# A change to a kernel

A Trainium2 kernel in raw Bass. Each change is traced through the code before it is run; then its result is given, and at the end why.

## The inputs

From the reference program:

~~~python
D_MODEL = 1024
BATCH = 1
SEQ = 512
DEPTH = 1
CHUNK = 64
Q_BLOCK = 128
FOX_HEADS = 8
FOX_HEAD_DIM = 64
FOX_WIDTH = FOX_HEADS * FOX_HEAD_DIM
GLA_HEADS = 4
GLA_KEY_DIM = 128
GLA_VAL_DIM = 256
GLA_QK_WIDTH = GLA_HEADS * GLA_KEY_DIM
GLA_V_WIDTH = GLA_HEADS * GLA_VAL_DIM
GLA_GATE_RANK = 16
GLA_GATE_TEMP = 16.0
GLA_NORM_EPS = 1e-5
PEER_HEADS = 8
PEER_N_KEYS = 128
PEER_N_EXPERTS = PEER_N_KEYS * PEER_N_KEYS
PEER_QUERY_DIM = 256
PEER_HALF = PEER_QUERY_DIM // 2
PEER_TOPK = 16
PEER_TOKEN_BLOCK = 128
ALPHA = (2.0 * DEPTH) ** 0.25
BETA = (8.0 * DEPTH) ** -0.25
LN_EPS = 1e-5
IN_SPLIT_SIZES = (FOX_WIDTH, FOX_WIDTH, FOX_WIDTH, FOX_HEADS,
                  GLA_QK_WIDTH, GLA_QK_WIDTH, GLA_V_WIDTH, GLA_V_WIDTH, GLA_GATE_RANK,
                  D_MODEL, D_MODEL)
IN_WIDTH = sum(IN_SPLIT_SIZES)
IN_SPLIT_POINTS = tuple(int(v) for v in np.cumsum(IN_SPLIT_SIZES)[:-1])
kernel_name = "hybrid_fox_gla_peer_block"
_drawn_inputs = setup_inputs
def setup_inputs(seed: int = 0) -> dict:
    key = jax.random.key(seed)
    ks = jax.random.split(key, 17)
    f32 = jnp.float32
    nrm = lambda k, shape: jax.random.normal(k, shape, f32)
    L = DEPTH
    return {
        "x": nrm(ks[0], (BATCH, SEQ, D_MODEL)),
        "w_in": nrm(ks[1], (L, D_MODEL, IN_WIDTH)) * D_MODEL ** -0.5,
        "fox_f_bias": 3.0 + 0.5 * nrm(ks[2], (L, FOX_HEADS)),
        "gla_gate_up": nrm(ks[3], (L, GLA_GATE_RANK, GLA_QK_WIDTH)) * GLA_GATE_RANK ** -0.5,
        "gla_gate_bias": 0.1 * nrm(ks[4], (L, GLA_QK_WIDTH)),
        "gla_norm_gain": 1.0 + 0.02 * nrm(ks[5], (L, GLA_HEADS, GLA_VAL_DIM)),
        "w_out_fox": nrm(ks[6], (L, FOX_WIDTH, D_MODEL)) * FOX_WIDTH ** -0.5,
        "w_out_gla": nrm(ks[7], (L, GLA_V_WIDTH, D_MODEL)) * GLA_V_WIDTH ** -0.5,
        "w_out": nrm(ks[8], (L, D_MODEL, D_MODEL)) * (D_MODEL ** -0.5 * BETA),
        "ln1_gain": 1.0 + 0.02 * nrm(ks[9], (L, D_MODEL)),
        "ln1_bias": 0.02 * nrm(ks[10], (L, D_MODEL)),
        "peer_w_query": nrm(ks[11], (L, D_MODEL, PEER_HEADS, PEER_QUERY_DIM)) * D_MODEL ** -0.5,
        "peer_sub_keys": nrm(ks[12], (L, PEER_HEADS, 2, PEER_N_KEYS, PEER_HALF)) * PEER_HALF ** -0.5,
        "peer_expert_u": nrm(ks[13], (L, PEER_N_EXPERTS, D_MODEL)) * D_MODEL ** -0.5,
        "peer_expert_v": nrm(ks[14], (L, PEER_N_EXPERTS, D_MODEL)) * BETA,
        "ln2_gain": 1.0 + 0.02 * nrm(ks[15], (L, D_MODEL)),
        "ln2_bias": 0.02 * nrm(ks[16], (L, D_MODEL)),
    }
def setup_inputs(seed=0):
    import zlib
    import numpy as np
    out = dict(_drawn_inputs(seed))
    spreads = {}
    factors = {'gla_norm_gain': 3.729, 'ln2_gain': 2.862, 'ln2_bias': 2.858}
    for name, (base, spread) in spreads.items():
        noise = np.random.default_rng([zlib.crc32(name.encode()), seed]).standard_normal(out[name].shape)
        drawn = base * np.exp(spread * noise) if base else spread * noise
        out[name] = __import__('jax').numpy.asarray(drawn.astype(out[name].dtype))
    for name, factor in factors.items():
        out[name] = (out[name] * factor).astype(out[name].dtype)
    return out
~~~

## The kernel

This version passes the check below. Parts that the changes do not touch are left out, as marked.

~~~python
from contextlib import ExitStack
import concourse.bass as bass
from concourse import mybir
ALU = mybir.AluOpType
ACT = mybir.ActivationFunctionType
AX = mybir.AxisListType
F32 = mybir.dt.float32
F32R = mybir.dt.float32r
BF16 = mybir.dt.bfloat16
U32 = mybir.dt.uint32
P = 128
D = 1024
S = 512
KC = D // P
TB = S // P
CHUNK = 64
NCH = S // CHUNK
FH, FD = 8, 64
GH, GK, GV = 4, 128, 256
# ... lines 20 to 37 left out
ND = S - P
# ... lines 39 to 59 left out
def build(nc, xT, x, mix_stream, fox_stream, small_w, fox_f_bias, gate_up, gate_bias, gla_gain,
          ln1_gain, ln1_bias, ln2_gain, ln2_bias, keysT, expert_uT, expert_v, out):
    gate_dram = nc.dram_tensor("gate_scratch", [NUNIT, P, NGB, UNIT * GB], F32, kind="Internal").ap()
    act_dram = nc.dram_tensor("activation_scratch", [NKEY, P, S], F32, kind="Internal").ap()
    with ExitStack() as ctx:
        origin = (nc.sbuf_base + 127) // 128 * 128
        ctx.enter_context(nc.sbuf_tensor("arena", [P, (411 * KIB // 2 + 128) // 4], F32))
        def at(name, shape, dt, kib):
            return nc.alloc_sbuf_tensor_at(name, shape, dt, offset=origin + int(kib * KIB))
# ... lines 69 to 71 left out
        x_hi = at("x_hi", [P, KC, S], F32R, 80)
        x_lo = at("x_lo", [P, KC, S], F32R, 96)
        Q = 112
        small_sb = at("small_sb", [P, KC, SMALL], F32, Q + 0)
        glrT = at("glrT", [GRANK + 1, S], F32, Q + 1.5)
        gate_up_sb = at("gate_up_sb", [GRANK + 1, GH * GK], F32, Q + 3.5)
        xT_raw = at("xT_raw", [P, KC, S], F32, Q + 48)
        f_hi = at("f_hi", [P, 4, S], F32R, Q + 0)
        f_lo = at("f_lo", [P, 4, S], F32R, Q + 8)
        fqT = at("fqT", [P, 4, S], F32, Q + 16)
        fkT = at("fkT", [P, 4, S], F32, Q + 24)
        fv = at("fv", [P, TB, 512], F32, Q + 32)
        kdec = at("kdec", [P, TB, 512], F32, Q + 40)
        gv = at("gv", [P, TB, D], F32, Q + 48)
        gqT = at("gqT", [P, GH, S], F32, Q + 64)
        la = at("la", [P, TB, 512], F32, Q + 72)
        probs = at("probs", [P, 4, S], F32, Q + 72)
        state = at("state", [P, 2, GH, GV], F32, Q + 16)
# ... lines 90 to 95 stand in the diff
        m_lo_parts = [at("m_lo_a", [P, 4, S], F32R, Q + 32), at("m_lo_b", [P, 4, S], F32R, Q + 80 + 3)]
        x1 = at("x1", [P, TB, D], F32, Q + 0)
        acc0 = at("acc0", [P, D], F32, Q + 16)
        ln_g1 = at("ln_g1", [P, D], F32, Q + 72)
        ln_b1 = at("ln_b1", [P, D], F32, Q + 76)
# ... lines 101 to 118 left out
        E = Q + 80
# ... lines 120 to 127 left out
        cum_hi = at("cum_hi", [FH, S], F32R, Q + 6)
        cum_lo = at("cum_lo", [FH, S], F32R, Q + 14)
        gla_gain_sb = at("gla_gain_sb", [P, D], F32, E + 3)
        cum = at("cum", [FH, S], F32, E + 7)
        logf = at("logf", [FH, S], F32, E + 9)
        logf2 = at("logf2", [FH, S], F32, E + 11)
        zero_row = at("zero_row", [FH, S], F32, Q + 72)
        tmp = at("tmp", [P, 2, S], F32, E + 9)
        pT = at("pT", [P, 2, S], F32, E + 9)
# ... lines 137 to 148 left out
        act_out = [at("act_out_a", [P, S], F32, Q + 56), at("act_out_b", [P, S], F32, Q + 58)]
# ... lines 150 to 152 left out
        etot = tiny[:, 80:112].rearrange("p (h c) -> p h c", h=GH)
# ... lines 154 to 159 left out
        sd = tiny[:, 220:224]
        f_bias = tiny[0:FH, 224:225]
        g0 = tiny[:, 64:64 + NPICK]
        token = tiny[:, 226:227]
        gsum = tiny[:, 232:240]
# ... lines 165 to 171 stand in the diff
        hi_done, split_done, quarter_used = sem("hi_done"), sem("split_done"), sem("quarter_used")
        const_made, pool_step = sem("const_made"), sem("pool_step")
        xt_in = [sem(f"xt_in{i}") for i in range(4)]
        small_in, gate_up_in, bias_in, gla_gain_in, gain_in = sem("small_in"), sem("gate_up_in"), sem("bias_in"), sem("gla_gain_in"), sem("gain_in")
        xt_hi, xt_split = sem("xt_hi"), sem("xt_split")
        sel_ready = sem("sel_ready")
# ... lines 178 to 184 stand in the diff
        rms_sqrt, silu_ready, o_gated = sem("rms_sqrt"), sem("silu_ready"), sem("o_gated")
        wout_done = sem("wout_done")
        oT_done, oT_hi, oT_split = sem("oT_done"), sem("oT_hi"), sem("oT_split")
        sig_ready, merged, m_hi_done, m_split = sem("sig_ready"), sem("merged"), sem("m_hi_done"), sem("m_split")
        x_in, ln_var, ln_sqrt, x1_ready, acc_ready = sem("x_in"), sem("ln_var"), sem("ln_sqrt"), sem("x1_ready"), sem("acc_ready")
        x1T_done, x1T_hi, x1T_split = sem("x1T_done"), sem("x1T_hi"), sem("x1T_split")
        q_evac, keys_in = sem("q_evac"), sem("keys_in")
        sc_done, sc_evac = sem("sc_done"), sem("sc_evac")
        best_ready, gate_exp, picks_ready, picks_turned = sem("best_ready"), sem("gate_exp"), sem("picks_ready"), sem("picks_turned")
        picks_evac, parts_ready, eidx_ready = sem("picks_evac"), sem("parts_ready"), sem("eidx_ready")
        gathered = [sem(f"gathered{i}") for i in range(GATHER)]
        act_got = [sem(f"act_got{i}") for i in range(NPICK // CHUNK_PICKS)]
        picked, value_split = sem("picked"), sem("value_split")
        oh_made, oh_ready, gm_done, gm_evac = sem("oh_made"), sem("oh_ready"), sem("gm_done"), sem("gm_evac")
        gm_written = [sem("gm_written_a"), sem("gm_written_b")]
        act_written = [sem("act_written_a"), sem("act_written_b")]
        gates_in = [sem("gates_in_a"), sem("gates_in_b")]
        act_in = [sem("act_in_a"), sem("act_in_b")]
        gelu_done, wt_mul, wt_hi_done, wt_done = sem("gelu_done"), sem("wt_mul"), sem("wt_hi_done"), sem("wt_done")
        ffn_done = sem("ffn_done")
        ln2_in, ln2_var, ln2_sqrt, y_ready, y_out = sem("ln2_in"), sem("ln2_var"), sem("ln2_sqrt"), sem("y_ready"), sem("y_out")
        act_step, dve_step = sem("act_step"), sem("dve_step")
        n_proj = 9 * 4
        first_merge = n_proj
        first_wout = first_merge + 4 * KC
        first_query = first_wout + 8
        first_expert = first_query + HP
        first_value = first_expert + NKEY
# ... lines 213 to 219 stand in the diff
            used = 0
            for h in range(halves):
                name, r = FILL[h // 2]
                if name == "gq":
                    used += h % 2
# ... lines 225 to 230 stand in the diff
            else:
                by_column = name in ("fq", "fk", "gq")
                eng.wait_ge(quarter_used, 4 * STREAMED.index(name) + (r + 1 if by_column else 4))
        def wait_split(eng, n):
            tile = n - first_expert
            if on_vector(tile):
                eng.wait_ge(value_split, sum(on_vector(k) for k in range(tile + 1)))
            else:
                eng.wait_ge(split_done, n + 1 - sum(on_vector(k) for k in range(tile + 1)))
        block = ctx.enter_context(nc.Block())
        @block.sync
        def _(sp):
# ... lines 243 to 251 left out
            for n in range(first_expert):
# ... lines 253 to 255 left out
                if first_merge <= n < first_wout and (n - first_merge) % 4 == 3:
                    load(n, fox_stream[(n - first_merge) // 4], 512)
# ... lines 258 to 269 left out
        def _(pool):
# ... lines 271 to 283 left out
            step(nc.gpsimd.affine_select(out=ident[:], in_=ident[:], compare_op=ALU.not_equal, fill=1.0, base=0,
                                         pattern=[[-1, P]], channel_multiplier=1))
            step(nc.gpsimd.affine_select(out=ident_b[:], in_=ident_b[:], compare_op=ALU.not_equal, fill=1.0, base=0,
                                         pattern=[[-1, P]], channel_multiplier=1))
            step(nc.gpsimd.affine_select(out=mask_b[:], in_=mask_b[:], compare_op=ALU.is_ge, fill=NEG, base=0,
                                         pattern=[[-1, P]], channel_multiplier=1))
            step(nc.gpsimd.affine_select(out=later[:], in_=later[:], compare_op=ALU.is_ge, fill=0.0, base=-1,
                                         pattern=[[-1, P]], channel_multiplier=1))
            step(nc.gpsimd.memset(later[CHUNK:P, 0:CHUNK], 0.0))
            step(nc.gpsimd.memset(chunk_ind[0:CHUNK, 0:1], 1.0))
            step(nc.gpsimd.memset(chunk_ind[CHUNK:P, 1:2], 1.0))
            step(nc.gpsimd.affine_select(out=head_sel_raw[:], in_=head_sel_raw[:], compare_op=ALU.not_equal, fill=-1.0, base=0,
# ... lines 296 to 304 left out
            for n in range(first_expert):
                fox = first_merge <= n < first_wout and (n - first_merge) % 4 == 3
                split_low(n, n % RING, 512 if fox else QW)
            acts = act_dram.rearrange("i j (t o) -> (i j t) o", o=1)
            rows = expert_v.rearrange("e p c -> (e p) c")
# ... lines 310 to 313 left out
            def gather_row(k):
                if k >= GATHER:
                    pool.wait_ge(picked, k - GATHER + 1)
                nc.gpsimd.indirect_dma_start(out=gat[:, k % GATHER, :], out_offset=None, in_=rows,
# ... lines 318 to 338 left out
        def _(pe):
            mm, tr = nc.tensor.matmul, nc.tensor.transpose
            def mm3(dst, l_hi, l_lo, r_hi, r_lo, first, last):
                mm(dst, l_lo, r_hi, start=first, stop=False)
                mm(dst, l_hi, r_lo, start=False, stop=False)
                return mm(dst, l_hi, r_hi, start=False, stop=last)
            quarter = [0]
            def columns(dst, a_hi, a_lo, kc=KC):
                n = quarter[0]
                pe.wait_ge(split_done, n + 1)
                s = n % RING
                for k in range(kc):
                    c = slice(k * P, (k + 1) * P)
                    ins = mm3(dst, w_hi[:, s, c], w_lo[:, s, c], a_hi[:, k, :], a_lo[:, k, :], k == 0, k == kc - 1)
                quarter[0] += 1
                return ins.then_inc(quarter_used, 1)
            def rows(dsts, a_hi, a_lo):
                for q in range(4):
                    n = quarter[0]
                    pe.wait_ge(split_done, n + 1)
                    s = n % RING
                    for kk in range(2):
                        k = 2 * q + kk
                        c = slice(kk * 512, kk * 512 + 512)
                        for t in range(TB):
                            r = slice(t * P, (t + 1) * P)
                            ins = mm3(dsts[t][:], a_hi[:, k, r], a_lo[:, k, r], w_hi[:, s, c], w_lo[:, s, c],
                                      k == 0, k == KC - 1)
                    ins.then_inc(quarter_used, 1)
                    quarter[0] += 1
                return ins
            pe.wait_ge(small_in, 16)
            for k in range(KC):
                if k % 2 == 0:
                    pe.wait_ge(xt_in[k // 2], 16)
                ins = mm(bank[7][0:SMALL, :], small_sb[:, k, :], xT_raw[:, k, :], start=(k == 0), stop=(k == KC - 1))
            ins.then_inc(small_done, 1)
            for u, name in enumerate(PT_UNITS):
                b = bank[4 * (u % 2):4 * (u % 2) + 4]
                if u == 0:
                    pe.wait_ge(xt_split, KC)
# ... lines 380 to 384 left out
                if name in ("fq", "fk", "gq"):
                    for c in range(4):
                        columns(b[c][:], x_hi, x_lo)
                elif name == "z":
                    pe.wait_ge(gate_up_in, 32)
                    for t in range(TB):
                        mm(b[t][:], glrT[:, t * P:(t + 1) * P], gate_up_sb[:], start=True, stop=True).then_inc(aux_done, 1)
                elif name == "sfx":
                    pe.wait_ge(la_ready, TB)
                    pe.wait_ge(const_made, 1)
                    for t in range(TB):
                        mm(b[t][:], later[:], la[:, t, :], start=True, stop=True).then_inc(aux_done, 1)
                elif name == "tot":
                    for h in range(GH):
                        for t in range(TB):
                            ins = mm(b[h][:, 2 * t:2 * t + 2], la[:, t, h * GK:(h + 1) * GK], chunk_ind,
                                     start=True, stop=True)
                        ins.then_inc(aux_done, 1)
# ... lines 403 to 420 stand in the diff
                        if k == 0:
                            pe.wait_ge(split_done, n + 1)
                        c = slice(k * P, (k + 1) * P)
                        ins = mm3(dst[:], w_hi[:, n % RING, c], w_lo[:, n % RING, c], x_hi[:, k, :], x_lo[:, k, :],
                                  k == 0, k == KC - 1)
                        if k == KC - 1:
                            ins.then_inc(quarter_used, 1)
                    else:
                        n = 4 * STREAMED.index(name) + k // 2
                        if r == 0 and k % 2 == 0:
                            pe.wait_ge(split_done, n + 1)
                        c, t = slice(k % 2 * 512, k % 2 * 512 + 512), slice(r * P, (r + 1) * P)
                        ins = mm3(dst[:], x_hi[:, k, t], x_lo[:, k, t], w_hi[:, n % RING, c], w_lo[:, n % RING, c],
# ... lines 434 to 442 stand in the diff
                    pe.wait_ge(sel_ready, 1)
                if i < NS:
                    h, qb = divmod(i, TB)
                    p0, c = place(h)
                    w = (qb + 1) * P
# ... lines 448 to 450 left out
                    mm(L[:, 0:w], fqT[p0:p0 + 64, c, qb * P:w], fkT[p0:p0 + 64, c, 0:w], start=True, stop=False)
                    mm(L[:, qb * P:w], ident_b[:], mask_b[:], start=False, stop=False)
                    mm(L[:, 0:w], head_sel[:, h, :], cum_lo[:, 0:w], start=False, stop=False)
                    mm(L[:, 0:w], head_sel[:, h, :], cum_hi[:, 0:w], start=False, stop=True).then_inc(fox_logits, 1)
                if 3 <= i < NS + 3:
# ... lines 456 to 463 left out
                if i >= 4:
                    s = i - 4
                    h, qb = divmod(s, TB)
                    p0, c = place(h)
                    pe.wait_ge(fox_pT, s + 1)
                    if h % 2 == 0 and qb == 0 and c >= 2:
                        pe.wait_ge(fox_split, c - 1)
                    for kb in range(qb + 1):
# ... lines 472 to 490 stand in the diff
                        t, p0 = r // 2, CHUNK * (r % 2)
# ... lines 492 to 502 stand in the diff
                for t in range(TB):
                    ins = tr(bank[v][:, t * P:(t + 1) * P], o[:, t, v * P:(v + 1) * P], ident[:])
                ins.then_inc(oT_done, 1)
            for d in range(KC):
                b = bank[4 * (d % 2):4 * (d % 2) + 4]
# ... lines 508 to 511 left out
                columns(b[0][:], x_hi, x_lo)
                columns(b[1][:], x_hi, x_lo)
                if d == 0:
                    pe.wait_ge(oT_split, KC)
# ... lines 516 to 524 left out
            pe.wait_ge(merged, KC - 1)
            for t in range(TB):
                r = slice(t * P, (t + 1) * P)
                for half in range(2):
                    for k in range(KC):
# ... lines 530 to 534 left out
                        ins = mm3(bank[2 * t + half][:], m_hi[:, k, r], m_lo_parts[k // 4][:, k % 4, r],
                                  w_hi[:, n % RING, c], w_lo[:, n % RING, c], k == 0, k == KC - 1)
                        if t == TB - 1 and k % 2 == 1:
                            ins.then_inc(quarter_used, 1)
                        elif k == KC - 1:
# ... lines 540 to 543 left out
            quarter[0] += 8
            pe.wait_ge(x1T_split, 2 * TB)
            for c in range(HP):
                if c >= 4:
                    pe.wait_ge(q_evac, c - 3)
                columns(bank[4 + c % 4][:], x_hi, x_lo)
            pe.wait_ge(q_evac, HP)
            pe.wait_ge(keys_in, 16)
            def key_scores(t):
                for g in range(4):
                    if t >= 1:
                        pe.wait_ge(sc_evac, 4 * (t - 1) + g + 1)
                    for j in range(4):
                        hp = 4 * g + j
                        ins = mm(bank[4 + g][:, j * P:(j + 1) * P], qT[:, t, hp, :], keys[:, hp, :],
                                 start=True, stop=True)
                    ins.then_inc(sc_done, 1)
            def score_tile(tile):
# ... lines 562 to 566 left out
                for c in range(KC):
                    w = slice(c * P, (c + 1) * P)
                    ins = mm3(bank[tile % 2][:], w_hi[:, s, w], w_lo[:, s, w], x_hi[:, c, :], x_lo[:, c, :],
                              c == 0, c == KC - 1)
                ins.then_inc(quarter_used, 1)
# ... lines 572 to 579 left out
            def gate_group(g):
# ... lines 581 to 583 left out
                for j in range(GT):
                    dst = bank[4 + g % 4][:, j * P:(j + 1) * P]
                    for part in (2, 1, 0):
                        ins = mm(dst, oh_j[:, g % 2, j // 2, :, j % 2], oh_gate[:, g % 2, part, j // 2, :, j % 2],
# ... lines 588 to 606 left out
            for v in range(NKEY - TAIL_TILES):
# ... lines 608 to 612 left out
                ins.then_inc(quarter_used, 1)
# ... lines 614 to 622 left out
        def _(sc):
# ... lines 624 to 630 left out
            def round_quarter(n, slot, width, land, free):
                sc.wait_ge(landed[slot % STAGE], land)
                if free is not None:
                    sc.wait_ge(quarter_used, free)
                act_f(w_hi[:, slot, 0:width], stage[:, slot % STAGE, 0:width], ACT.Copy).then_inc(hi_done, 1)
            def ahead(n):
                for m in range(next_hi[0], n + 1):
                    fox = first_merge <= m < first_wout and (m - first_merge) % 4 == 3
                    round_quarter(m, m % RING, 512 if fox else QW, 16 * (m // STAGE + 1),
                                  m - RING + 1 if m >= RING else None)
                next_hi[0] = max(next_hi[0], n + 1)
# ... lines 642 to 645 left out
            for k in range(KC):
                if k % 2 == 0:
                    sc.wait_ge(xt_in[k // 2], 16)
                if k == 4:
                    ahead(0)
                act_f(x_hi[:, k, :], xT_raw[:, k, :], ACT.Copy).then_inc(xt_hi, 1)
            ahead(3)
            sc.wait_ge(const_made, 1)
            sc.wait_ge(small_done, 1)
            act_f(glrT[0:GRANK, :], bank[7][32:32 + GRANK, :], ACT.Copy).then_inc(glr_ready, 1)
# ... lines 656 to 658 left out
            step(act_f(logf2[:], logf2[:], ACT.Exp, scale=-1.0))
            act_f(logf2[:], logf2[:], ACT.Ln, bias=1.0).then_inc(ff_ready, 1)
            act_f(head_sel[:], head_sel_raw[:], ACT.Copy).then_inc(sel_ready, 1)
            for u, name in enumerate(PT_UNITS):
                for r in range(4):
                    b = bank[4 * (u % 2) + r]
                    seen = 4 * sum(x not in AUX for x in PT_UNITS[:u])
                    ahead(seen + 5 + (r if name in ("fq", "fk") else 0 if name in AUX else 3))
                    wait_product(sc, name, r)
                    if name == "fq":
                        if r == 0:
                            sc.wait_ge(xt_split, KC)
                        act_f(fqT[:, r, :], b[:], ACT.Copy, scale=FD ** -0.5).then_inc(proj_evac, 1)
                    elif name == "fk":
                        act_f(fkT[:, r, :], b[:], ACT.Copy).then_inc(proj_evac, 1)
                    elif name == "fv":
                        act_f(fv[:, r, :], b[:], ACT.Copy).then_inc(proj_evac, 1)
                    elif name == "z":
# ... lines 677 to 680 left out
                        step(act_f(la[:, r, :], b[:], ACT.Copy))
                        step(act_f(tmp[:, r % 2, :], la[:, r, :], ACT.Abs))
                        step(act_f(tmp[:, r % 2, :], tmp[:, r % 2, :], ACT.Exp, scale=-1.0))
                        act_f(tmp[:, r % 2, :], tmp[:, r % 2, :], ACT.Ln, bias=1.0).then_inc(proj_evac, 1)
                    elif name == "sfx":
                        if r == 0:
                            sc.wait_ge(la_ready, TB)
                        act_f(kdec[:, r, :], b[:], ACT.Exp, scale=1.0 / GATE_TEMP).then_inc(proj_evac, 1)
                    elif name == "tot":
                        act_f(etot[:, r, :], b[:, 0:NCH], ACT.Exp, scale=1.0 / GATE_TEMP).then_inc(proj_evac, 1)
# ... lines 691 to 705 stand in the diff
                    sc.wait_ge(fox_max, i + 1)
                    if i >= 4:
                        sc.wait_ge(fox_turned, i - 3)
                    act_f(probs[:, i % 4, 0:w], fox_bank[i % 2][:, 0:w], ACT.Exp, bias=negmax[:, i:i + 1],
                          accum_out=psums[:, i:i + 1]).then_inc(fox_exp, 1)
                if 3 <= i < NS + 3:
                    s = i - 3
                    w = (s % TB + 1) * P
                    sc.wait_ge(fox_turned, s + 1)
# ... lines 715 to 734 stand in the diff
                                    accum_out=ss[:, 4 * t + 2 * half + j:4 * t + 2 * half + j + 1])
# ... lines 736 to 747 stand in the diff
            def round_merged(d):
                sc.wait_ge(merged, d + 1)
                act_f(m_hi[:, d, :], sig_b[:, d % 2, :], ACT.Copy).then_inc(m_hi_done, 1)
            for d in range(KC):
                b = bank[4 * (d % 2):4 * (d % 2) + 4]
                if d >= 2:
                    sc.wait_ge(merged, d - 1)
                ahead(first_merge + 4 * d + 5)
                sc.wait_ge(quarter_used, first_merge + 4 * d + 1)
# ... lines 757 to 759 left out
                ahead(first_merge + 4 * d + 7)
                if d >= 2:
                    sc.wait_ge(m_split, d - 1)
                sc.wait_ge(quarter_used, first_merge + 4 * d + 2)
                act_f(sig_b[:, d % 2, :], b[1][:], ACT.Sigmoid).then_inc(sig_ready, 1)
            sc.wait_ge(quarter_used, first_wout)
            sc.dma_start(x1[:], x.rearrange("(t p) d -> p t d", p=P)).then_inc(x_in, 16)
            ahead(first_wout + 7)
            round_merged(KC - 1)
            sc.dma_start(keys[:], keysT).then_inc(keys_in, 16)
            sc.wait_ge(m_split, KC)
            sc.dma_start(ln_g1[:], ln1_gain.broadcast_to([P, D])).then_inc(gain_in, 16)
            sc.dma_start(ln_b1[:], ln1_bias.broadcast_to([P, D])).then_inc(gain_in, 16)
            def round_x1(t):
                for half in range(2):
                    sc.wait_ge(x1T_done, 2 * t + half + 1)
                    act_f(x_hi[:, 4 * half:4 * half + 4, t * P:(t + 1) * P],
                          bank[2 * t + half][:].rearrange("p (k t) -> p k t", k=4), ACT.Copy).then_inc(x1T_hi, 1)
# ... lines 778 to 782 left out
            ahead(first_query + 1)
            round_x1(TB - 1)
            for c in range(HP):
                ahead(first_query + c + 5)
                sc.wait_ge(quarter_used, first_query + c + 1)
                act_f(qT[:, :, c, :], bank[4 + c % 4][:].rearrange("p (t n) -> p t n", t=TB), ACT.Copy).then_inc(q_evac, 1)
                if c == 0:
                    act_f(acc0[:], x1[:, 0, :], ACT.Copy, scale=ALPHA).then_inc(acc_ready, 1)
            for t in range(TB):
                for g in range(4):
                    sc.wait_ge(sc_done, 4 * t + g + 1)
                    act_f(score[t][:, 4 * g:4 * g + 4, :],
                          bank[4 + g][:].rearrange("p (a n) -> p a n", a=4), ACT.Copy).then_inc(sc_evac, 1)
# ... lines 796 to 798 left out
            def evac_picks(t):
                r = slice((t - 1) * P, t * P)
                sc.wait_ge(picks_turned, t)
                act_f(pick_keys[:, :, r], bank[2][:, 0:2 * P].rearrange("p (a t) -> p a t", a=2), ACT.Copy)
                act_f(gate_parts[:, 0, r], bank[2][:, 2 * P:3 * P], ACT.Copy).then_inc(picks_evac, 1)
            def gelu_tile(t):
                sc.wait_ge(quarter_used, first_expert + t + 1)
# ... lines 806 to 811 left out
            def evac_group(g):
# ... lines 813 to 816 left out
                act_f(gstage[b % 2][:, :, GT * j:GT * j + GT],
                      bank[4 + g % 4][:].rearrange("p (t i) -> p i t", t=GT), ACT.Copy).then_inc(gm_evac, 1)
# ... lines 819 to 822 left out
            def load_unit(u):
# ... lines 824 to 827 left out
                sc.dma_start(act[:, u % 2], act_dram[UNIT * u:UNIT * u + UNIT, :, P:S].rearrange("c p t -> p c t")
                             ).then_inc(act_in[u % 2], 16)
            def round_weight(v):
                sc.wait_ge(wt_mul, v + 1)
                if v >= WT:
                    sc.wait_ge(quarter_used, first_value + v - WT + 1)
                act_f(wt_hi[:, v % WT, :], act[:, v // UNIT % 2, v % UNIT, :], ACT.Copy).then_inc(wt_hi_done, 1)
            last_group_tile = FIRST_GATE + GATE_SPAN - 1
            for t in range(NKEY):
# ... lines 837 to 841 left out
                ahead(first_expert + t + 4)
# ... lines 843 to 855 left out
            for v in range(1, NKEY):
                round_weight(v)
                if v + 3 < NKEY:
                    ahead(first_value + v + 3)
# ... lines 860 to 871 left out
        def _(dve):
# ... lines 873 to 878 left out
            for k in range(KC):
                dve.wait_ge(xt_hi, k + 1)
                v.tensor_tensor(x_lo[:, k, :], xT_raw[:, k, :], x_hi[:, k, :], ALU.subtract).then_inc(xt_split, 1)
# ... lines 882 to 887 left out
            for r in range(TB):
                dve.wait_ge(proj_evac, 8 + r + 1)
                v.scalar_tensor_tensor(out=la[:, r, :], in0=la[:, r, :], scalar=0.0, in1=tmp[:, r % 2, :],
                                       op0=ALU.min, op1=ALU.subtract).then_inc(la_ready, 1)
            NS = FH * TB
            for i in range(NS + 5):
                if i < NS:
# ... lines 895 to 905 stand in the diff
                    dve.wait_ge(fox_exp, s + 1)
                    step(v.reciprocal(recips[:, s:s + 1], psums[:, s:s + 1]))
                    v.tensor_scalar(probs[:, s % 4, 0:w], probs[:, s % 4, 0:w], recips[:, s:s + 1], None,
                                    ALU.mult).then_inc(fox_norm, 1)
                if i >= 5 and (i - 5) % 8 == 7:
                    c = (i - 5) // 8
                    dve.wait_ge(fox_hi, c + 1)
# ... lines 913 to 927 stand in the diff
            dve.wait_ge(gla_gain_in, 16)
            for t in range(TB):
                for h in range(GH):
                    c = slice(h * GV, (h + 1) * GV)
                    ins = v.scalar_tensor_tensor(out=o[:, t, c], in0=o[:, t, c], scalar=rs[:, 4 * t + h:4 * t + h + 1],
# ... lines 933 to 942 stand in the diff
            def split_merged(d):
                dve.wait_ge(m_hi_done, d + 1)
                v.tensor_tensor(m_lo_parts[d // 4][:, d % 4, :], sig_b[:, d % 2, :], m_hi[:, d, :],
                                ALU.subtract).then_inc(m_split, 1)
            for d in range(KC):
                b = bank[4 * (d % 2):4 * (d % 2) + 4]
                dve.wait_ge(sig_ready, 2 * d + 2)
                dve.wait_ge(quarter_used, first_merge + 4 * d + 4)
                v.tensor_tensor(sig_a[:, d % 2, :], sig_a[:, d % 2, :], b[3][:], ALU.mult)
                step(v.tensor_tensor(sig_b[:, d % 2, :], sig_b[:, d % 2, :], b[2][:], ALU.mult))
# ... lines 953 to 955 left out
            split_merged(KC - 1)
# ... lines 957 to 961 left out
            def norm_apply(src, t, gain, bias, var, sqrt, done):
                dve.wait_ge(var, t + 1)
                v.scalar_tensor_tensor(out=src, in0=src, scalar=mv[:, t, 0:1], in1=gain[:],
                                       op0=ALU.subtract, op1=ALU.mult)
                dve.wait_ge(sqrt, t + 1)
                step(v.reciprocal(sd[:, t:t + 1], sd[:, t:t + 1]))
                v.scalar_tensor_tensor(out=src, in0=src, scalar=sd[:, t:t + 1], in1=bias[:],
                                       op0=ALU.mult, op1=ALU.add).then_inc(done, 1)
            def split_x1(t):
                for half in range(2):
                    dve.wait_ge(x1T_hi, 2 * t + half + 1)
                    k = slice(4 * half, 4 * half + 4)
                    v.tensor_tensor(x_lo[:, k, t * P:(t + 1) * P], bank[2 * t + half][:].rearrange("p (k t) -> p k t", k=4),
                                    x_hi[:, k, t * P:(t + 1) * P], ALU.subtract).then_inc(x1T_split, 1)
            dve.wait_ge(x_in, 16)
            dve.wait_ge(gain_in, 32)
            for t in range(TB):
                for half in range(2):
                    if t < TB - 1:
                        dve.wait_ge(wout_done, 2 * t + half + 1)
                    else:
                        dve.wait_ge(quarter_used, first_wout + 4 * half + 4)
                    c = slice(half * 512, half * 512 + 512)
                    ins = v.scalar_tensor_tensor(out=x1[:, t, c], in0=x1[:, t, c], scalar=ALPHA, in1=bank[2 * t + half][:],
                                                 op0=ALU.mult, op1=ALU.add)
# ... lines 987 to 994 left out
            def add_pick(k):
# ... lines 996 to 998 left out
                v.scalar_tensor_tensor(out=acc0[:], in0=gat[:, k % GATHER, :], scalar=weight[:, k:k + 1], in1=acc0[:],
                                       op0=ALU.mult, op1=ALU.add).then_inc(picked, 1)
            def weigh_picks(c):
                r = slice(c * CHUNK_PICKS, (c + 1) * CHUNK_PICKS)
                dve.wait_ge(act_got[c], 16 * CHUNK_PICKS)
                step(v.tensor_tensor(weight[:, r], weight[:, r], g0[:, r], ALU.mult))
# ... lines 1005 to 1034 left out
            def decode(t):
# ... lines 1036 to 1040 left out
                for a in range(2):
# ... lines 1042 to 1044 left out
                    ins = v.tensor_tensor(eq, eq, ti[:, :, a, :].unsqueeze(2).broadcast_to(square), ALU.mult)
# ... lines 1046 to 1048 left out
            def finish_gates(t):
# ... lines 1050 to 1054 left out
                if t == 0:
                    step(v.tensor_tensor(g0.rearrange("p (h k) -> p h k", h=PH), gx, share, ALU.mult))
                else:
                    v.tensor_tensor(gx, gx, share, ALU.mult).then_inc(picks_ready, 1)
# ... lines 1059 to 1067 left out
            step(v.scalar_tensor_tensor(out=spare[:], in0=ijg[:, 0, 0, :], scalar=float(NKEY), in1=ijg[:, 0, 1, :],
                                        op0=ALU.mult, op1=ALU.add))
            v.tensor_copy(eidx[:], spare[:])
            step(v.tensor_scalar(spare[:], spare[:], float(S), None, ALU.mult))
# ... lines 1072 to 1086 left out
            def one_hots(g):
# ... lines 1088 to 1093 left out
                for part in range(3):
                    ins = v.tensor_tensor(oh_gate[:, g % 2, part], oh_i[:, g % 2],
                                          by_pair(gate_parts[:, part, tok]), ALU.mult)
# ... lines 1097 to 1101 left out
            def weigh(w):
# ... lines 1103 to 1107 left out
                v.tensor_tensor(a, a, gates[:, u % 2, :, k, :], ALU.mult).then_inc(wt_mul, 1)
# ... lines 1109 to 1139 left out
            for t in range(1, TB):
                for half in range(2):
                    c = slice(half * 512, half * 512 + 512)
                    dve.wait_ge(ffn_done, 2 * (t - 1) + half + 1)
                    ins = v.scalar_tensor_tensor(out=x1[:, t, c], in0=x1[:, t, c], scalar=ALPHA, in1=bank[2 * t + half][:],
                                                 op0=ALU.mult, op1=ALU.add)
# ... lines 1146 to 1148 left out
def kernel(**inputs):
# ... lines 1150 to 1156 left out
    widths = [512, 512, 512, FH, GH * GK, GH * GK, D, D, GRANK, D, D]
    at = [sum(widths[:i]) for i in range(len(widths))]
    fq, fk, fv, ff, gq, gk, gv, gg, glr, mga, mgb = [w_in[:, a:a + n] for a, n in zip(at, widths)]
# ... lines 1160 to 1162 left out
    def rows(w, half, q):
        return w[2 * P * q:2 * P * (q + 1), 512 * half:512 * half + 512].reshape(2, P, 512).transpose(1, 0, 2).reshape(P, 1024)
    quarters = [columns(fq, c) for c in range(4)] + [columns(fk, c) for c in range(4)]
    quarters += [rows(fv, 0, q) for q in range(4)] + [rows(gk, 0, q) for q in range(4)]
    quarters += [columns(gq, c) for c in range(4)]
    quarters += [rows(w, half, q) for w in (gv, gg) for half in range(2) for q in range(4)]
    w_gla, w_fox, w_out = of("w_out_gla"), of("w_out_fox"), of("w_out")
    for d in range(D // P):
        quarters += [columns(mga, d), columns(mgb, d), columns(w_gla, d)]
    quarters += [rows(w_out, half, q) for half in range(2) for q in range(4)]
    w_query = of("peer_w_query").reshape(D, HP * P)
    quarters += [columns(w_query, c) for c in range(HP)]
    arrays = {
        "xT": x.reshape(S, KC, P).transpose(2, 1, 0),
        "x": x.reshape(S, D),
        "mix_stream": np.stack(quarters),
        "fox_stream": np.stack([columns(w_fox, d) for d in range(D // P)]),
        "small_w": np.concatenate([ff, ff, ff, ff, glr], axis=1).reshape(KC, P, SMALL).transpose(1, 0, 2),
# ... lines 1181 to 1187 left out
        "expert_uT": of("peer_expert_u").reshape(NKEY, NKEY, KC, P).transpose(0, 3, 2, 1).reshape(NKEY, P, D),
# ... lines 1189 to 1194 left out
    out = nc.dram_tensor("out_0", (S, D), F32, kind="ExternalOutput").ap()
    build(nc, out=out, **args)
    r = run_bass_kernel_spmd(nc, [{f"in_{k}": a for k, a in arrays.items()}], core_ids=[0])
    return r.results[0]["out_0"].reshape(1, S, D)
~~~

## The check

Each version is built for the chip and then run in the instruction-level simulator with its race detector on. The run must end, and the outputs must be finite and agree with the reference within bounds. A version can fail by a data race, a semaphore race, a deadlock, NaN or inf, wrong values, a read of memory that it has not written, or a refusal by the build. The simulator fills memory that was never written with NaN and refuses most reads of bytes that still belong to an earlier tile. The race detector takes semaphore waits and drains, with what follows from them, as order. Queue order serves between TensorE's matmuls and transposes, except in the row-tile case below; on another engine it does not order a compute instruction's write after an earlier compute instruction's read, whatever the distance. It also counts as data races, when nothing orders them, two engines on one PSUM bank and 32-partition quadrant, reads included; two matmuls from different row tiles of one tiling mode into one bank and quadrant; and two Pool instructions in which different Q7 cores both read or both write the same 16 partitions, the cores being counted from each operand's start partition. A wait on an engine's compute instruction covers its earlier compute instructions. Most reads of SBUF or PSUM bytes last written under another tensor's name are refused, padding included.

## Change 1, to the kernel above

~~~diff
--- before.py
+++ after.py
@@ -90,6 +90,7 @@
         o = at("o", [P, TB, D], F32, Q + 24)
         o_hi = at("o_hi", [P, KC, S], F32R, Q + 40)
         o_lo = at("o_lo", [P, KC, S], F32R, Q + 56)
+        silu_a = at("silu_a", [P, TB, S], F32, Q + 72)
         sig_a = at("sig_a", [P, 2, S], F32, Q + 72)
         sig_b = at("sig_b", [P, 2, S], F32, Q + 76)
         m_hi = at("m_hi", [P, KC, S], F32R, Q + 16)
@@ -165,7 +166,8 @@
         grec = tiny[:, 240:248]
         bank = [ctx.enter_context(nc.psum_tensor(f"bank{i}", [P, 512], F32)) for i in range(8)]
         fox_bank = [bank[0], bank[1]]
-        fill_bank = [bank[2], bank[7]]
+        fill_bank = [bank[2 if p % 2 == 0 else 7] for p in range(5 * TB)] + [bank[4], bank[5], bank[7], bank[6]]
+        o_bank = [[bank[4], bank[5]], [bank[6], bank[3]]]
         def sem(name):
             return ctx.enter_context(nc.semaphore(name))
         landed = [sem(f"landed{i}") for i in range(STAGE)]
@@ -178,7 +180,7 @@
         small_done, glr_ready, ff_ready, cum_ready = sem("small_done"), sem("glr_ready"), sem("ff_ready"), sem("cum_ready")
         aux_done, proj_evac = sem("aux_done"), sem("proj_evac")
         la_ready, kdec_ready = sem("la_ready"), sem("kdec_ready")
-        fill_evac = sem("fill_evac")
+        fill_done, fill_evac = sem("fill_done"), sem("fill_evac")
         fox_logits, fox_max, fox_exp, fox_norm = sem("fox_logits"), sem("fox_max"), sem("fox_exp"), sem("fox_norm")
         fox_turned, fox_pT, fox_pv, fox_hi, fox_split = sem("fox_turned"), sem("fox_pT"), sem("fox_pv"), sem("fox_hi"), sem("fox_split")
         kv_done, state_done, o_read, o_evac = sem("kv_done"), sem("state_done"), sem("o_read"), sem("o_evac")
@@ -213,7 +215,8 @@
         PT_UNITS = ["fq", "fk", "z", "fv", "sfx", "tot"]
         AUX = ["z", "sfx", "tot"]
         FILL = [("gk", r) for r in range(TB)] + [("gq", r) for r in range(TB)]
-        FILL += [("gv0", r) for r in range(TB)] + [("gv1", r) for r in range(TB)]
+        FILL += [(name, r) for name in ("gv0", "gv1", "gg0", "gg1") for r in range(TB)]
+        FILL_LAG = 2
         STREAMED = ["fq", "fk", "fv", "gk", "gq", "gv0", "gv1", "gg0", "gg1"]
         first_fill = 4 * STREAMED.index("gk")
         def fill_quarters_used(halves):
@@ -225,6 +228,14 @@
                 elif r == TB - 1:
                     used += 2
             return used
+        def wait_fill(eng, p):
+            name, r = FILL[p]
+            if name == "gq":
+                eng.wait_ge(quarter_used, first_fill + 4 + r + 1)
+            elif r == TB - 1:
+                eng.wait_ge(quarter_used, 4 * STREAMED.index(name) + 4)
+            else:
+                eng.wait_ge(fill_done, sum(q != "gq" and rr < TB - 1 for q, rr in FILL[:p + 1]))
         def wait_product(eng, name, r):
             if name in AUX:
                 eng.wait_ge(aux_done, 4 * AUX.index(name) + r + 1)
@@ -403,18 +414,22 @@
                 else:
                     rows(b, x_hi, x_lo)
             NS = FH * TB
-            assert len(FILL) * 2 == NS
+            assert 8 * TB == NS
             pe.wait_ge(proj_evac, 4 * PT_UNITS.index("sfx") + 3)
             def place(h):
                 return 64 * (h % 2), h // 2
             def fill(i):
                 p, half = divmod(i, 2)
                 name, r = FILL[p]
-                dst = fill_bank[p % 2]
+                dst = fill_bank[p]
                 if half == 0 and 2 <= p < 2 + TB:
                     pe.wait_ge(kdec_ready, p - 1)
-                elif half == 0 and p >= 2 + TB:
+                elif half == 0 and 2 + TB <= p < 5 * TB:
                     pe.wait_ge(fill_evac, p - 1 - TB)
+                elif half == 0 and p == 5 * TB + 2:
+                    pe.wait_ge(fill_evac, 4 * TB)
+                elif half == 0 and p >= 5 * TB:
+                    pe.wait_ge(o_evac, TB if p == 5 * TB + 3 else TB - 1)
                 for k in range(4 * half, 4 * half + 4):
                     if name == "gq":
                         n = first_fill + 4 + r
@@ -434,9 +449,11 @@
                                   k == 0, k == KC - 1)
                         if r == TB - 1 and k % 2 == 1:
                             ins.then_inc(quarter_used, 1)
+                        elif r < TB - 1 and k == KC - 1:
+                            ins.then_inc(fill_done, 1)
             for i in range(NS + 4):
-                if i < NS:
-                    fill(i)
+                if FILL_LAG <= i < NS + FILL_LAG:
+                    fill(i - FILL_LAG)
                 if i == 0:
                     pe.wait_ge(proj_evac, 4 * len(PT_UNITS))
                     pe.wait_ge(cum_ready, 1)
@@ -472,19 +489,21 @@
                         ins = mm(bank[5 + c % 2][p0:p0 + 64, qb * P:(qb + 1) * P], fv[:, kb, h * FD:(h + 1) * FD],
                                  pT[:, s % 2, kb * P:(kb + 1) * P], start=(kb == 0), stop=(kb == qb))
                     ins.then_inc(fox_pv, 1)
-            quarter[0] += 16
-            pe.wait_ge(fill_evac, 3 * TB)
             pe.wait_ge(kdec_ready, TB)
             pe.wait_ge(fox_pT, NS)
             for c in range(NCH + 1):
                 if c == 1:
                     pe.wait_ge(fox_split, 4)
+                if c < NCH:
+                    fill(NS + c)
                 for h in range(GH):
                     if c < NCH:
                         t, p0 = c // 2, CHUNK * (c % 2)
+                        if c == 0:
+                            pe.wait_ge(fill_evac, 3 * TB)
                         if c >= 1:
                             pe.wait_ge(state_done, 4 * (c - 1) + h + 1)
-                        mm(bank[h][:, 0:GV], kdec[p0:p0 + CHUNK, t, h * GK:(h + 1) * GK],
+                        mm(bank[h // 2][:, (h % 2) * GV:(h % 2 + 1) * GV], kdec[p0:p0 + CHUNK, t, h * GK:(h + 1) * GK],
                            gv[p0:p0 + CHUNK, t, h * GV:(h + 1) * GV], start=True, stop=True).then_inc(kv_done, 1)
                     if c >= 1:
                         r = c - 1
@@ -492,11 +511,11 @@
                         if r % 2 == 0 and t >= 2 and h == 0:
                             pe.wait_ge(o_evac, t - 1)
                         pe.wait_ge(state_done, 4 * r + h + 1)
-                        mm(bank[4 + 2 * (t % 2) + h // 2][p0:p0 + CHUNK, (h % 2) * GV:(h % 2 + 1) * GV],
+                        mm(o_bank[t % 2][h // 2][p0:p0 + CHUNK, (h % 2) * GV:(h % 2 + 1) * GV],
                            gqT[:, h, r * CHUNK:(r + 1) * CHUNK], state[:, r % 2, h, :], start=True, stop=True).then_inc(o_read, 1)
-            rows(bank[0:4], x_hi, x_lo)
-            pe.wait_ge(o_evac, TB)
-            rows(bank[4:8], x_hi, x_lo)
+            for i in range(2 * 5 * TB, 2 * len(FILL)):
+                fill(i)
+            quarter[0] += 24
             for v in range(KC):
                 if v % 4 == 0:
                     pe.wait_ge(o_gated, v + 4)
@@ -691,15 +710,16 @@
             NS = FH * TB
             def evac_fill(p):
                 name, r = FILL[p]
-                b = fill_bank[p % 2]
-                sc.wait_ge(fox_logits, 2 * p + 2)
+                wait_fill(sc, p)
                 if name == "gq":
-                    act_f(gqT[:, r, :], b[:], ACT.Copy, scale=GK ** -0.5).then_inc(fill_evac, 1)
+                    act_f(gqT[:, r, :], fill_bank[p][:], ACT.Copy, scale=GK ** -0.5).then_inc(fill_evac, 1)
+                elif name == "gg0":
+                    act_f(silu_a[:, r, :], fill_bank[p][:], ACT.Silu).then_inc(fill_evac, 1)
                 else:
                     c = 512 * (name == "gv1")
                     if p == 2 * TB:
                         sc.wait_ge(xt_split, KC)
-                    act_f(gv[:, r, c:c + 512], b[:], ACT.Copy).then_inc(fill_evac, 1)
+                    act_f(gv[:, r, c:c + 512], fill_bank[p][:], ACT.Copy).then_inc(fill_evac, 1)
             for i in range(NS + 5):
                 if i < NS:
                     w = (i % TB + 1) * P
@@ -715,20 +735,23 @@
                     if s >= 2:
                         sc.wait_ge(fox_pv, s - 1)
                     act_f(pT[:, s % 2, 0:w], bank[3 + s % 2][:, 0:w], ACT.Copy).then_inc(fox_pT, 1)
-                if i % 2 == 0 and TB <= i // 2 - 1 < len(FILL):
-                    evac_fill(i // 2 - 1)
-                ahead(first_fill + fill_quarters_used(min(max(i - 1, 0), NS)) + 7)
+                done = i - FILL_LAG
+                if done % 2 == 0 and TB <= done // 2 - 1 < 4 * TB:
+                    evac_fill(done // 2 - 1)
+                ahead(first_fill + fill_quarters_used(min(max(done, 0), NS)) + 7)
                 if i >= 5 and (i - 5) % 8 == 7:
                     c = (i - 5) // 8
                     sc.wait_ge(fox_pv, i - 4)
                     act_f(f_hi[:, c, :], bank[5 + c % 2][:], ACT.Copy).then_inc(fox_hi, 1)
             sc.dma_start(gla_gain_sb[:], gla_gain.broadcast_to([P, D])).then_inc(gla_gain_in, 16)
             for t in range(TB):
+                ahead(first_fill + fill_quarters_used(NS + 2 * t + 1) + 7)
+                evac_fill(4 * TB + t)
                 sc.wait_ge(o_read, 8 * (t + 1))
                 if t >= 1:
                     sc.wait_ge(o_evac, t)
                 for half in range(2):
-                    b = bank[4 + 2 * (t % 2) + half]
+                    b = o_bank[t % 2][half]
                     act_f(o[:, t, half * 512:half * 512 + 512], b[:], ACT.Copy)
                     for j in range(2):
                         ins = act_f(tmp[:, half, j * GV:(j + 1) * GV], b[:, j * GV:(j + 1) * GV], ACT.Square,
@@ -736,12 +759,13 @@
                 ins.then_inc(o_evac, 1)
             sc.wait_ge(o_evac, TB)
             act_f(rs, ss, ACT.Sqrt, bias=eps_col, scale=1.0 / GV).then_inc(rms_sqrt, 1)
-            for r in range(8):
-                ahead(first_merge - 8 + 8 + 4 * (r // 4))
-                wait_product(sc, f"gg{r // 4}", r % 4)
+            for r in range(TB):
+                p = 5 * TB + r
+                ahead(first_fill + fill_quarters_used(2 * p + 2) + 7)
+                wait_fill(sc, p)
                 if r >= 2:
-                    sc.wait_ge(o_gated, r - 1)
-                act_f(tmp[:, r % 2, :], bank[r][:], ACT.Silu).then_inc(silu_ready, 1)
+                    sc.wait_ge(o_gated, TB + r - 1)
+                act_f(tmp[:, r % 2, :], fill_bank[p][:], ACT.Silu).then_inc(silu_ready, 1)
             for v in range(KC):
                 sc.wait_ge(oT_done, v + 1)
                 act_f(o_hi[:, v, :], bank[v][:], ACT.Copy).then_inc(oT_hi, 1)
@@ -895,11 +919,12 @@
                     w = (i % TB + 1) * P
                     dve.wait_ge(fox_logits, i + 1)
                     v.tensor_reduce(negmax[:, i:i + 1], fox_bank[i % 2][:, 0:w], AX.X, ALU.max, negate=True).then_inc(fox_max, 1)
-                if i % 2 == 0 and 0 <= i // 2 - 1 < TB:
-                    r = i // 2 - 1
+                done = i - FILL_LAG
+                if done % 2 == 0 and 0 <= done // 2 - 1 < TB:
+                    r = done // 2 - 1
                     dve.wait_ge(proj_evac, 4 * PT_UNITS.index("sfx") + r + 1)
-                    dve.wait_ge(fox_logits, 2 * r + 2)
-                    v.tensor_tensor(kdec[:, r, :], fill_bank[r % 2][:], kdec[:, r, :], ALU.mult).then_inc(kdec_ready, 1)
+                    wait_fill(dve, r)
+                    v.tensor_tensor(kdec[:, r, :], fill_bank[r][:], kdec[:, r, :], ALU.mult).then_inc(kdec_ready, 1)
                 if 1 <= i < NS + 1:
                     s = i - 1
                     w = (s % TB + 1) * P
@@ -913,15 +938,16 @@
                     v.tensor_tensor(f_lo[:, c, :], bank[5 + c % 2][:], f_hi[:, c, :], ALU.subtract).then_inc(fox_split, 1)
             for c in range(NCH):
                 for h in range(GH):
+                    kv = bank[h // 2][:, (h % 2) * GV:(h % 2 + 1) * GV]
                     dve.wait_ge(kv_done, 4 * c + h + 1)
                     if c >= 2:
                         dve.wait_ge(o_read, 4 * (c - 2) + h + 1)
                     if c == 0:
-                        v.tensor_copy(state[:, 0, h, :], bank[h][:, 0:GV]).then_inc(state_done, 1)
+                        v.tensor_copy(state[:, 0, h, :], kv).then_inc(state_done, 1)
                     else:
                         dve.wait_ge(state_done, 4 * (c - 1) + h + 1)
                         v.scalar_tensor_tensor(out=state[:, c % 2, h, :], in0=state[:, 1 - c % 2, h, :],
-                                               scalar=etot[:, h, c:c + 1], in1=bank[h][:, 0:GV],
+                                               scalar=etot[:, h, c:c + 1], in1=kv,
                                                op0=ALU.mult, op1=ALU.add).then_inc(state_done, 1)
             dve.wait_ge(rms_sqrt, 1)
             step(v.reciprocal(rs, rs))
@@ -933,10 +959,15 @@
                                                  in1=gla_gain_sb[:, c], op0=ALU.mult, op1=ALU.mult)
             step(ins)
             for r in range(8):
-                dve.wait_ge(silu_ready, r + 1)
                 half, t = divmod(r, TB)
                 c = slice(half * 512, half * 512 + 512)
-                v.tensor_tensor(o[:, t, c], o[:, t, c], tmp[:, r % 2, :], ALU.mult).then_inc(o_gated, 1)
+                if half == 0:
+                    dve.wait_ge(fill_evac, 3 * TB + t + 1)
+                    gate = silu_a[:, t, :]
+                else:
+                    dve.wait_ge(silu_ready, t + 1)
+                    gate = tmp[:, t % 2, :]
+                v.tensor_tensor(o[:, t, c], o[:, t, c], gate, ALU.mult).then_inc(o_gated, 1)
             for k in range(KC):
                 dve.wait_ge(oT_hi, k + 1)
                 v.tensor_tensor(o_lo[:, k, :], bank[k][:], o_hi[:, k, :], ALU.subtract).then_inc(oT_split, 1)
~~~

### Trace

**Step 1. Hunks in order.**
- New `silu_a` [P,4,512] f32 at Q+72, 8 KiB.
- `fill_bank` becomes a list: p 0..19 alternate banks 2 and 7, p 20..23 use banks 4, 5, 7, 6. `o_bank` is [[4,5],[6,3]].
- New semaphore `fill_done`.
- `FILL` grows to 24 entries (gg0 at p 16..19, gg1 at p 20..23); `FILL_LAG = 2`.
- New `wait_fill`, on `quarter_used` or `fill_done`.
- PE `fill`: assert changed; new bank-free waits on `fill_evac` and `o_evac`; `fill_done` increments; fills lag by 2.
- PE GLA loop: `fill(32+c)` added; kv moves from `bank[h][:, 0:GV]` to half of `bank[h // 2]`; o uses `o_bank`; the two `rows` calls are replaced by `fill(40..47)`; `quarter[0] += 24`.
- Scalar: `evac_fill` uses `wait_fill`, Silu into `silu_a`; lagged evacuation; o evacuation from `o_bank`; gg1 Silu into `tmp`.
- Vector: kdec multiply lagged; state update reads the half bank `kv`; gating reads `silu_a` or `tmp`.

**Step 2. Counts.** `8 * TB` = 32 = `NS`, so the assert holds. Fills now cover gk, gq, gv0, gv1, gg0, gg1: 24 quarters, equal to the old 16 + 4 + 4. `first_fill` = 12, and 12 + 24 = 36 = `n_proj`.

**Step 3. `wait_fill`.**
- `fill_done` rises once for each non-gq product with r < 3, on the k = 7 matmul. p=0 needs 1, p=2 needs 3, p=8 needs 4, p=16 needs 10, p=22 needs 15. The sum formula gives those values.
- p=3 waits `quarter_used` ≥ 16: gk r=3 increments at k = 1, 3, 5, 7 take 12 to 16.
- p=4 (gq, r=0) waits 17. p=23 waits 36.
- Only TensorE increments either semaphore, and the Trainium skill, TensorE: Matmul & The Clock Gate, states that matmuls complete in program order. Each value names one matmul.

**Step 4. Fill bank reuse.**
- p=2..5 wait `kdec_ready` ≥ p−1, the vector read of p−2 in the same bank.
- `fill_evac` counts from p=4. For p=6 the wait is 1, the evacuation of p=4. For p=19 it is 14, the evacuation of p=17 in bank 7.
- p=22 (bank 7) waits 16, the evacuation of p=19.
- p=20, 21 (banks 4, 5) wait `o_evac` ≥ 3: t=2 is the last user of `o_bank[0]`. p=23 (bank 6) waits 4, covering t=3.
All of these close on the quoted waits.

**Step 5. Does the lagged loop stall?** PE runs `fill(i-2)` for i = 2..33, halves 0..31. Scalar evacuates p at i = 2p+4 (p=4 at i=12, p=15 at i=34); p finishes on PE at i = 2p+3. PE needs that evacuation at the start of p+2, i = 2p+6. Scalar at i = 2p+4 needs `fox_max` 2p+5 and `fox_turned` 2p+2, all issued by PE at i ≤ 2p+4. No cycle appears. In the GLA loop p=16 fills at c=0,1. p=18 at c=4 waits for evacuation 16, which scalar does before t=0. p=19 at c=6 waits for evacuation 17, which follows `o_read` ≥ 8, issued by c=2. The `ahead` bound depends on lines 225 to 227 of `fill_quarters_used`, only partly printed.

**Step 6. `silu_a` over `probs`.** Both sit at Q+72. The first write is `evac_fill(16)`, after scalar's `sc.wait_ge(fox_turned, s + 1)` for s=31. That wait covers the PE reads of `probs`; the transposes themselves are in lines left out. Vector reads `silu_a[:, t]` after `fill_evac` ≥ 13+t, which is the increment of p = 16+t, written under the same name. Closed.

**Step 7. `o_bank[1][1]` = bank 3.** Bank 3 held the turned probabilities; `pe.wait_ge(fox_pT, NS)` precedes the GLA loop. t=3 reuses it after `o_evac` ≥ 2. The o matmuls use `start=True, stop=True` as single writes, so cleared bits harm nothing, and scalar reads only after `o_read` ≥ 8(t+1). Closed.

**Step 8. The kv banks: are heads h and h+1 kept apart in time?** Heads 0 and 1 now share bank 0, columns 0:256 and 256:512; heads 2 and 3 share bank 1. The output has M = GK = 128 partitions, all four quadrants.
- PE, c=0, h=0: waits `fill_evac` ≥ 12, writes `bank[0][:, 0:256]`, `kv_done` = 1.
- Vector, c=0, h=0: `dve.wait_ge(kv_done, 1)`, then `v.tensor_copy(state[:, 0, 0, :], kv)` reads `bank[0][:, 0:256]`, then `state_done` = 1.
- PE, c=0, h=1: the only wait is `fill_evac` ≥ 12, already met; `if c >= 1` skips the `state_done` wait, and no o matmul is issued at c=0. It writes `bank[0][:, 256:512]`.
- The vector read is ordered after the h=0 matmul only. It neither waits for `kv_done` 2 nor is waited on by the h=1 matmul.

Two engines touch bank 0 in the same quadrants with nothing between them. The Trainium skill, PSUM — Partial Sum Buffer, states that such a pair collides even on disjoint columns of the bank, and the check counts it as a data race. The old code gave each head its own bank, so the pair did not exist. The same happens for h=2, 3 in bank 1.

**Step 9. Later chunks.** At c=1, h=0 PE waits `state_done` ≥ 1, the read of head 0 only, then writes `bank[0][:, 0:256]` while vector may be reading `bank[0][:, 256:512]` for c=0, h=1 (`state_done` 2). At c=7, h=2 the wait is 27, while the read giving 28 is of bank 1. The conflict repeats on every chunk.

**Step 10. Remaining places.** The gg1 Silu writes `tmp[:, r % 2]` after `sc.wait_ge(o_evac, TB)`, and for r=2 waits `o_gated` ≥ 5, the vector read at r=4 of `tmp[:, 0]`. The transposes into `bank[v]` wait `o_gated` ≥ 4 for banks 0..3 and ≥ 8 for banks 4..7; 8 follows `silu_ready` 4, the last read of bank 6. Banks 0 and 1 are free because PE waited `state_done` 32 at c=8. All new operands are SBUF or PSUM reads legal for scalar and vector.

**Step 11. Weighing.** Counts, fill banks, `silu_a` and `o_bank` close on printed waits, and no stall is visible before the GLA loop. The first fault is step 8: the h=1 kv matmul into bank 0 against the vector copy of head 0 from bank 0 at c=0, unordered on every schedule. The forecast is a PSUM bank conflict reported as a data race.

Verdict before the run: it fails with a data race (chance of passing: 3 in 100).

### Result

The version failed with a data race.

~~~text
PsumBankConflict: PSUM bank conflict (core 0): DVE READ(bank0) and the earlier PE WRITE(bank0) both use PSUM bank 0, partitions 0-31, and nothing orders them: the earlier instruction is PE instruction #1006 and engine DVE is only synchronized with PE instructions through #1005.
Prior Instruction I-3428 :  PE Matmult wait:S[fill_evac]>=12 out=[dt.float32@bank0_set+256:[[512, 128], [1, 256]]] in=[dt.float32@gv_64_set+256:[[4096, 64], [1, 256]], dt.float32@kdec_63_set+128:[[2048, 64], [1, 128]]] start_tensor_calc=True stop_tensor_calc=True tile_size=(64, 128) tile_position=(0, 0)  update:S[kv_done]++1
Current Instruction I-15754 : DVE TensorCopy wait:S[kv_done]>=1 out=[dt.float32@state_68_set:[[2048, 128], [1, 256]]] in=[dt.float32@bank0_set:[[512, 128], [1, 256]]]  update:S[state_done]++1
~~~

## Trying a fix

Steps 8 and 9 found this: the PE write at `bank0_set+256` is head 1, the DVE read after `kv_done` 1 is head 0. A repair can order whole head pairs both ways: vector waits for both matmuls, and the next chunk's matmuls wait for both reads.

~~~diff
--- before.py
+++ after.py
@@ -503,5 +503,5 @@
                             pe.wait_ge(fill_evac, 3 * TB)
                         if c >= 1:
-                            pe.wait_ge(state_done, 4 * (c - 1) + h + 1)
+                            pe.wait_ge(state_done, 4 * (c - 1) + h // 2 * 2 + 2)
                         mm(bank[h // 2][:, (h % 2) * GV:(h % 2 + 1) * GV], kdec[p0:p0 + CHUNK, t, h * GK:(h + 1) * GK],
                            gv[p0:p0 + CHUNK, t, h * GV:(h + 1) * GV], start=True, stop=True).then_inc(kv_done, 1)
@@ -940,5 +940,5 @@
                 for h in range(GH):
                     kv = bank[h // 2][:, (h % 2) * GV:(h % 2 + 1) * GV]
-                    dve.wait_ge(kv_done, 4 * c + h + 1)
+                    dve.wait_ge(kv_done, 4 * c + h // 2 * 2 + 2)
                     if c >= 2:
                         dve.wait_ge(o_read, 4 * (c - 2) + h + 1)
~~~

Each vector read now follows both kv matmuls of its bank, and the next write follows both reads, which also orders the row tiles of alternate chunks. The new risk is a stall: before the second kv matmul of a pair, TensorE needs only the previous chunk's states, so no cycle forms. Banks 2 to 7 close on the printed waits. What remains is a fault hidden behind this one, perhaps in left-out lines of the ring accounting. Chance of passing: 87 in 100.

The patched version passed the check.

The run confirms that ordering each head pair both ways removes the conflict; the patched version was not run on a chip. The patch cures the fault and keeps the packed banks. It gives up the overlap of head h's copy with head h+1's matmul, for even h. The forecast's "TensorE needs only the previous chunk's states" is false: `fill(NS + c)` has its own waits before the first pair, and `pe.wait_ge(o_evac, t - 1)` can come between the two matmuls of heads 0 and 1. That wait closes no cycle, since all that it needs of TensorE, fills and o products, is issued before it. The forecast's "Banks 2 to 7 close on the printed waits" says too much: lines 456 to 463 and 508 to 511, which hold part of the code around the turned probabilities and the merge, are left out.

## Why change 1 failed

The deciding rule is that two engines on one PSUM bank and 32-partition quadrant must be ordered. The Trainium skill, PSUM — Partial Sum Buffer, says that disjoint columns still collide, raising `PSUM_COLLISION`, and that colliding reads mostly return wrong data. A run on a chip could therefore give wrong results whenever the two accesses overlap (not run). Before the change each head had its own `bank[h]`.

The trace in hindsight. The forecast of the trace was right, and step 8 decided it. Two remarks in step 5 are false, though the verdict does not rest on them: lines 225 to 227 of `fill_quarters_used` are printed in full as context of the diff, and `fox_max` is raised by the vector `tensor_reduce` that reads the logits, not by PE. Step 9's repeat of the conflict at c ≥ 1 was not reached by the failing run, but it follows from the printed waits; the patched version orders those chunks through its `state_done` wait. Step 9 missed a second fault at the same place: the c=1, h=0 matmul, from the row tile at partition 64, writes bank 0 with only `state_done` 1 behind it, which does not cover the c=0, h=1 matmul from the row tile at partition 0 into the same bank and quadrants. Queue order does not serve across row tiles of one tiling mode in one bank and quadrant, and the patched `state_done` wait orders this pair too. Steps 5 and 6 rested partly on left-out lines: the value of `RING`, on which the waits inside `ahead` depend, and the transposes behind `fox_turned`. The patched version keeps the lagged attention loop and `silu_a` at Q+72, which settles those doubts for the simulator only.

To carry over. Waits kept per half order bytes, not the bank and quadrant.
